# A change to a kernel

A Trainium2 kernel in Tile for eight cores. Each change is traced through the code before it is run; then its result is given, and at the end why.

## The inputs

From the reference program:

~~~python
D_MODEL = 1024
BATCH = 1
SEQ = 2048
DEPTH = 1
D_MIX = D_MODEL
HEAD_DIM = 64
W_A = D_MIX // 4
W_B = D_MIX // 4
W_C = D_MIX - W_A - W_B
N_HEADS_A = W_A // HEAD_DIM
N_Q_HEADS = W_C // HEAD_DIM
GQA_GROUP = 4
N_KV_HEADS = N_Q_HEADS // GQA_GROUP
KV_W = N_KV_HEADS * HEAD_DIM
CHUNK = 128
CONV_WIDTH = 31
CONV_PAD = CONV_WIDTH // 2
WINDOW = 128
BLOCK = 128
N_BUCKETS = 32
MAX_DISTANCE = 128
LN_EPS = 1e-5
NEG_INF = -1e30
DEEPNORM_ALPHA = (2 * DEPTH) ** 0.25
DEEPNORM_BETA = (8 * DEPTH) ** -0.25
SPLITS = (W_A, W_A, W_A,
          W_B, W_B, W_B,
          W_C, KV_W, KV_W, W_C)
D_IN = 3 * W_A + 3 * W_B + 2 * W_C + 2 * KV_W
kernel_name = 'hybrid_gmlp_conformer_swa_deepnorm'
_drawn_inputs = setup_float32
def setup_float32(seed: int = 0) -> dict:
    key = jax.random.key(0)
    ks = jax.random.split(key, 20)
    f32 = jnp.float32
    nrm = lambda k, shape: jax.random.normal(k, shape, f32)
    return {
        'x': nrm(ks[0], (BATCH, SEQ, D_MODEL)),
        'ln_in_g': 1.0 + 0.05 * nrm(ks[1], (D_MODEL,)),
        'ln_in_b': 0.02 * nrm(ks[2], (D_MODEL,)),
        'w_in': nrm(ks[3], (DEPTH, D_MODEL, D_IN)) * D_MODEL ** -0.5,
        'gmlp_ln_g': 1.0 + 0.05 * nrm(ks[4], (DEPTH, W_A)),
        'gmlp_ln_b': 0.02 * nrm(ks[5], (DEPTH, W_A)),
        'w_spatial': nrm(ks[6], (DEPTH, N_HEADS_A, CHUNK, CHUNK)) * CHUNK ** -0.5,
        'b_spatial': 1.0 + 0.1 * nrm(ks[7], (DEPTH, N_HEADS_A, CHUNK)),
        'conv_w': nrm(ks[8], (DEPTH, CONV_WIDTH, W_B)) * CONV_WIDTH ** -0.5,
        'conv_b': 0.02 * nrm(ks[9], (DEPTH, W_B)),
        'conv_ln_g': 1.0 + 0.05 * nrm(ks[10], (DEPTH, W_B)),
        'conv_ln_b': 0.02 * nrm(ks[11], (DEPTH, W_B)),
        'attn_sink': 0.5 * nrm(ks[12], (DEPTH, N_Q_HEADS)),
        'rel_bias': 0.5 * nrm(ks[13], (N_BUCKETS, N_Q_HEADS)),
        'w_out': nrm(ks[14], (DEPTH, D_MIX, D_MODEL)) * (D_MIX ** -0.5) * DEEPNORM_BETA,
        'post_ln_g': 1.0 + 0.05 * nrm(ks[15], (DEPTH, D_MODEL)),
        'post_ln_b': 0.02 * nrm(ks[16], (DEPTH, D_MODEL)),
    }
def setup_float32(seed=0):
    import zlib
    import numpy as np
    out = dict(_drawn_inputs(seed))
    spreads = {}
    factors = {'gmlp_ln_g': 8.0,
     'gmlp_ln_b': 45.328,
     'b_spatial': 5.95,
     'conv_b': 8.0,
     'conv_ln_g': 8.0,
     'conv_ln_b': 43.067,
     'attn_sink': 64.0,
     'rel_bias': 5.396,
     'post_ln_b': 2.861}
    for name, (base, spread) in spreads.items():
        noise = np.random.default_rng([zlib.crc32(name.encode()), seed]).standard_normal(out[name].shape)
        drawn = base * np.exp(spread * noise) if base else spread * noise
        out[name] = __import__('jax').numpy.asarray(drawn.astype(out[name].dtype))
    for name, factor in factors.items():
        out[name] = (out[name] * factor).astype(out[name].dtype)
    return out
def setup_inputs():
    return {k: jnp.asarray(v).astype(jnp.bfloat16) for k, v in setup_float32(0).items()}
~~~

## The kernel

This version passes the check below. Lines that stand in the diff are not repeated here, as marked.

~~~python
import contextlib
import math
import ml_dtypes
import numpy as np
import concourse.bass as bass
from concourse import mybir
from concourse.libnrt import PhysicalAddress, get_dma_mask_from_physical, logical_to_physical_core_id
F32 = mybir.dt.float32
BF = mybir.dt.bfloat16
ACT = mybir.ActivationFunctionType
OP = mybir.AluOpType
# ... lines 12 to 19 stand in the diff
    n = abs(rel)
    if n < 8:
        b = n
    else:
        v = np.float32(np.log(np.float32(n) / np.float32(8.0))) / np.float32(math.log(128 / 8)) * np.float32(8)
        b = min(8 + int(v), 15)
    return b + (16 if rel > 0 else 0)
def kernel(tc, ins, outs):
    nc = tc.nc
    out = outs[0]
    x = ins["x"][0]
    w_in = ins["w_in"][0]
    w_out = ins["w_out"][0]
    bf = ml_dtypes.bfloat16
    ident_np = np.eye(128, dtype=np.float32)
    c_np = np.zeros((128, 288), np.float32)
    c_np[:, 0:128] = ident_np
    c_np[:, 128:256] = ident_np[:, ::-1]
    c_np[:, 256:288] = np.tile(np.eye(32, dtype=np.float32), (4, 1))
    c_bf = nc.inline_tensor(c_np.astype(bf), name="cmat")
    oh = np.zeros((33, 512), np.float32)
    for j in range(511):
        rel = j - 255
        if abs(rel) <= 128:
            oh[_bucket(rel), j] = 1.0
        else:
            oh[32, j] = NEG
    oh[32, 511] = NEG
    oh_d = nc.inline_tensor(oh.astype(bf), name="onehot")
    with (
        tc.sbuf_pool(name="sb", bufs=1) as sb,
        tc.sbuf_pool(name="wk", bufs=2) as wk,
        tc.psum_pool(name="ps", bufs=1) as ps,
        tc.tile_pool(name="dr", bufs=1, space=bass.MemoryType.DRAM) as dr,
    ):
        def ptile(tag, bufs, shape, dt=F32):
            return ps.tile(shape, dt, name=tag, tag=tag, bufs=bufs)
        def pA(shape, dt=F32):
            return ptile("pA", 3, shape, dt)
        mm = nc.tensor.matmul
        order = contextlib.ExitStack()
        order.enter_context(tc.manual_schedule())
        xs = sb.tile([128, 2, 1024], BF, name="xs")
        cm = sb.tile([128, 288], BF, name="cm")
        ident = cm[:, 0:128]
        jrev = cm[:, 128:256]
        eye32 = cm[:, 256:288]
        oht = sb.tile([33, 512], BF, name="oht")
        rb = sb.tile([33, 8], BF, name="rb")
        sink = sb.tile([128, 8], BF, name="sink")
        vrow = sb.tile([32, 128], BF, name="vrow")
# ... lines 71 to 77 stand in the diff
            nc.sync.dma_start(out=wt[:, :, a:b], in_=wv[:, :, a:b])
        def frow(q, r0, nm):
            a = ins[nm]
            a = a if len(a.shape) == 1 else a[0]
            n = a.shape[0] // 128
            q.dma_start(out=vrow[r0:r0 + n, :], in_=a.rearrange("(k p) -> k p", p=128))
        for i in range(2):
            nc.sync.dma_start(out=xs[:, i, :], in_=x[i * 128:(i + 1) * 128, :])
        nc.scalar.dma_start(out=cm[:], in_=c_bf[:, :])
        frow(nc.scalar, 0, "ln_in_g")
        frow(nc.scalar, 8, "ln_in_b")
        nc.scalar.dma_start(out=rb[0:32, :], in_=ins["rel_bias"][:, :])
        nc.scalar.dma_start(out=oht[:], in_=oh_d[:, :])
        frow(nc.sync, 16, "conv_b")
        frow(nc.sync, 18, "conv_ln_g")
# ... lines 93 to 98 stand in the diff
        gl0 = sb.tile([128, 1], BF, name="gl0")
        nc.scalar.activation(gl0[:], zt0[:], ACT.Gelu_apprx_tanh)
        mhalf = sb.tile([128, 2], F32, name="mhalf")
# ... lines 102 to 230 stand in the diff
        nc.sync.dma_start(out=wo[64:128, 4:8, :], in_=w_out[768:1024].rearrange("(k p) n -> p k n", p=64))
        gpb = sb.tile([128, 2, 1024], BF, name="gpb")
        nc.sync.dma_start(out=gpb[:, 0, :], in_=ins["post_ln_g"][0].partition_broadcast(128))
        nc.sync.dma_start(out=gpb[:, 1, :], in_=ins["post_ln_b"][0].partition_broadcast(128))
        pu = fproj(0)
        ug = sb.tile([128, 2, 256], BF, name="ug")
        nc.scalar.activation(ug[:], pu[:], ACT.Gelu_apprx_tanh)
        pav = pA([128, 2, 256])
        av = sb.tile([128, 2, 256], BF, name="av")
        for c in range(2):
# ... lines 241 to 262 stand in the diff
        wsT = sb.tile([128, 4, 128], BF, name="wsT")
        nc.scalar.copy(wsT[:], pws[:])
        mvA = sb.tile([128, 2, 2], F32, name="mvA")
        for c in range(2):
            st = wk.tile([128, 6], F32, name="stv")
# ... lines 268 to 280 stand in the diff
                    w0 = 1536 + 256 * g + 64 * t
# ... lines 282 to 293 stand in the diff
                for g in range(2):
                    w0 = 2304 + 256 * g + 64 * t
                    mm(pg[64 * g:64 * g + 64, :], lhsT=wt[:, k, w0:w0 + 64], rhs=xT[:, k, :],
                       start=(k == 0), stop=(k == 7), tile_position=(0, 64 * g), skip_group_check=True)
# ... lines 298 to 448 stand in the diff
~~~

## The check

Each version is built for the chip and then run in the instruction-level simulator with its race detector on. The run must end, and the outputs must be finite and agree with the reference within bounds. A version can fail by a data race, a semaphore race, a deadlock, NaN or inf, wrong values, a read of memory that it has not written, or a refusal by the build. The simulator fills memory that was never written with NaN and refuses most reads of bytes that still belong to an earlier tile. Tile gives a tile its slot at its first write; tiles of one tag take their slots in the order in which the code first writes them, while other ready work may be reordered; a deadlock over slots is found when the kernel is built.

## Change 1, to the kernel above

~~~diff
--- before.py
+++ after.py
@@ -12,8 +12,8 @@
 NEG = -1e30
 EPS = 1e-5
 ALPHA = 2.0 ** 0.25
-SP = mybir.EngineType.SP
 POOL = mybir.EngineType.Pool
+WARM = 40
 def input_shard_spec():
     return {"x": (None, ("core_a", "core_b", "hbm"), None)}
 def _bucket(rel):
@@ -71,7 +71,13 @@
         wl = sb.tile([8, 8, 4, 32], BF, name="wl")
         wt = sb.tile([128, 8, 2816], BF, name="wt")
         wv = w_in.rearrange("(k p) n -> p k n", p=128)
+        bsr = sb.tile([1, 4, 128], BF, name="bsr")
+        wsr = sb.tile([128, 4, 128], BF, name="wsr")
+        gAb = sb.tile([128, 2, 256], BF, name="gAb")
         cw = ins["conv_w"][0]
+        one1 = sb.tile([128, 128], BF, name="one1")
+        nc.gpsimd.memset(one1[:], 1.0)
+        nc.gpsimd.memset(wl[:].rearrange("u g s c -> u (g s c)").bitcast(F32), 0.0)
         nc.vector.memset(vrow[:], 0.0)
         nc.vector.memset(rb[32:33, :], 1.0)
         def wload(a, b):
@@ -93,6 +99,9 @@
         frow(nc.sync, 20, "conv_ln_b")
         wload(2048, 2304)
         nc.scalar.dma_start(out=sink[:], in_=ins["attn_sink"][0].partition_broadcast(128))
+        for s in range(4):
+            nu = 8 if s < 3 else 7
+            nc.sync.dma_start(out=wl[0:nu, :, s, :], in_=cw[s::4].rearrange("u (g c) -> u g c", c=32))
         wload(768, 1280)
         zt0 = sb.tile([128, 1], F32, name="zt0")
         nc.vector.memset(zt0[:], 0.0)
@@ -102,129 +111,143 @@
         nc.gpsimd.memset(mhalf[:], -0.5)
         ones = sb.tile([128, 128], BF, name="ones")
         nc.gpsimd.memset(ones[:], 1.0 / 256.0)
-        one1 = sb.tile([128, 128], BF, name="one1")
-        nc.gpsimd.memset(one1[:], 1.0)
-        nc.gpsimd.memset(wl[:].rearrange("u g s c -> u (g s c)").bitcast(F32), 0.0)
-        kvy = sb.tile([128, 4, 288], BF, name="kvy")
+        kvy = sb.tile([128, 4, 290], BF, name="kvy")
         for b in (0, 3):
             nc.gpsimd.memset(kvy[:, b, :], 0.0)
-            nc.gpsimd.memset(kvy[:, b, 287:288], NEG)
-        nc.gpsimd.memset(kvy[:, 1:3, 286:288], 0.0)
-        pl = pA([8, 512])
-        mm(pl[:], lhsT=rb[:], rhs=oht[:], start=True, stop=True)
-        lin = sb.tile([8, 512], BF, name="lin")
-        nc.scalar.copy(lin[:], pl[:])
-        lind = dr.tile([8, 512], BF, name="lind")
-        nc.sync.dma_start(out=lind[:], in_=lin[:])
-        wload(0, 512)
-        bt = sb.tile([128, 8, 640], BF, name="bt")
-        la = lind[:]
-        nc.sync.dma_start(out=bt[:, :, 128:512], in_=bass.AP(la.tensor, la.offset, [[1, 128], [512, 8], [1, 384]]))
-        for s in range(4):
-            nu = 8 if s < 3 else 7
-            nc.sync.dma_start(out=wl[0:nu, :, s, :], in_=cw[s::4].rearrange("u (g c) -> u g c", c=32))
-        wload(1536, 2048)
-        bsr = sb.tile([1, 4, 128], BF, name="bsr")
-        nc.sync.dma_start(out=bsr[:], in_=ins["b_spatial"][:, :, :])
-        wsr = sb.tile([128, 4, 128], BF, name="wsr")
-        nc.sync.dma_start(out=wsr[:], in_=ins["w_spatial"][0].rearrange("h i j -> i h j"))
-        gAb = sb.tile([128, 2, 256], BF, name="gAb")
-        nc.sync.dma_start(out=gAb[:, 0, :], in_=ins["gmlp_ln_g"][0].partition_broadcast(128))
-        nc.sync.dma_start(out=gAb[:, 1, :], in_=ins["gmlp_ln_b"][0].partition_broadcast(128))
-        wload(2304, 2816)
-        xh = sb.tile([128, 2, 1024], BF, name="xh")
-        xT = sb.tile([128, 8, 256], BF, name="xT")
+            nc.gpsimd.memset(kvy[:, b, 288:290], NEG)
+        nc.gpsimd.memset(kvy[:, 1:3, 288:290], 0.0)
+        halo = [kvy[:, 0, :], kvy[:, 3, :]]
+        ots = [sb.tile([128, 8, 1024], BF, name=f"ot{c}") for c in range(2)]
+        def zero(c, q):
+            nc.gpsimd.memset(ots[c][:, q, :].bitcast(F32), 0.0)
         def rstd_of(var_ap, n, tag, eps=EPS):
             v = wk.tile([128, n], F32, name=tag + "v")
             nc.vector.tensor_scalar(v[:], var_ap, eps, None, op0=OP.add)
             r = wk.tile([128, n], F32, name=tag + "r")
             nc.gpsimd.tensor_tensor(r[:], v[:], mhalf[:, 0:n], op=OP.pow)
             return r
-        ots = [sb.tile([128, 8, 1024], BF, name=f"ot{c}") for c in range(2)]
-        def zero(c, q):
-            nc.gpsimd.memset(ots[c][:, q, :].bitcast(F32), 0.0)
-        for q in range(5):
-            zero(0, q)
-        mvs = []
-        rs_ = []
-        for i in range(2):
-            st = wk.tile([128, 2, 6], F32, name="st")
-            for h in range(2):
-                nc.vector.bn_stats(st[:, h, :], xs[:, i, h * 512:(h + 1) * 512])
-            mv = wk.tile([128, 2], F32, name="mv")
-            nc.vector.bn_aggr(mv[:], st[:])
-            rs_.append(rstd_of(mv[:, 1:2], 1, "ln"))
-            mvs.append(mv)
-        fv = sb.tile([128, 32], F32, name="fv")
-        for i in range(2):
-            nc.vector.tensor_scalar(xh[:, i, :], xs[:, i, :], mvs[i][:, 0:1], rs_[i][:, 0:1], op0=OP.subtract, op1=OP.mult)
-            if i == 0:
-                pv = pA([128, 32], BF)
-                nc.tensor.transpose(pv[:], vrow[:], ident[0:32, 0:32])
-                nc.vector.tensor_copy(fv[:], pv[:])
-        for i in range(2):
-            pt = pA([128, 8, 128], BF)
+        def phys(arm):
+            rk = arm.logical % 8
+            base = arm.logical - rk
+            return rk, [logical_to_physical_core_id(base + q, arm.node_id_4, trn_type="TRN2") for q in range(8)]
+        def width(a, b):
+            return bin(get_dma_mask_from_physical(a, b)).count("1")
+        yT = sb.tile([128, 8, 256], BF, name="yT")
+        with tc.collective(replica_groups=[list(range(8))], shared_outs=halo, sems=1, alternate_barrier_sems=True) as cc:
+            pwu = pA([128, 128])
+            for q in range(WARM):
+                mm(pwu[:], lhsT=one1[:], rhs=one1[:], start=True, stop=True)
+            pl = pA([8, 512])
+            mm(pl[:], lhsT=rb[:], rhs=oht[:], start=True, stop=True)
+            lin = sb.tile([8, 512], BF, name="lin")
+            nc.scalar.copy(lin[:], pl[:])
+            lind = dr.tile([8, 512], BF, name="lind")
+            nc.sync.dma_start(out=lind[:], in_=lin[:])
+            wload(0, 512)
+            bt = sb.tile([128, 8, 640], BF, name="bt")
+            la = lind[:]
+            nc.sync.dma_start(out=bt[:, :, 128:512], in_=bass.AP(la.tensor, la.offset, [[1, 128], [512, 8], [1, 384]]))
+            nc.sync.dma_start(out=bsr[:], in_=ins["b_spatial"][:, :, :])
+            nc.sync.dma_start(out=wsr[:], in_=ins["w_spatial"][0].rearrange("h i j -> i h j"))
+            nc.sync.dma_start(out=gAb[:, 0, :], in_=ins["gmlp_ln_g"][0].partition_broadcast(128))
+            nc.sync.dma_start(out=gAb[:, 1, :], in_=ins["gmlp_ln_b"][0].partition_broadcast(128))
+            wload(1536, 2048)
+            xh = sb.tile([128, 2, 1024], BF, name="xh")
+            xT = sb.tile([128, 8, 256], BF, name="xT")
+            for q in range(5):
+                zero(0, q)
+            mvs = []
+            rs_ = []
+            for i in range(2):
+                st = wk.tile([128, 2, 6], F32, name="st")
+                for h in range(2):
+                    nc.vector.bn_stats(st[:, h, :], xs[:, i, h * 512:(h + 1) * 512])
+                mv = wk.tile([128, 2], F32, name="mv")
+                nc.vector.bn_aggr(mv[:], st[:])
+                rs_.append(rstd_of(mv[:, 1:2], 1, "ln"))
+                mvs.append(mv)
+            fv = sb.tile([128, 32], F32, name="fv")
+            for i in range(2):
+                nc.vector.tensor_scalar(xh[:, i, :], xs[:, i, :], mvs[i][:, 0:1], rs_[i][:, 0:1], op0=OP.subtract, op1=OP.mult)
+                if i == 0:
+                    pv = pA([128, 32], BF)
+                    nc.tensor.transpose(pv[:], vrow[:], ident[0:32, 0:32])
+                    nc.vector.tensor_copy(fv[:], pv[:])
+            for i in range(2):
+                ptd = pA([128, 5, 128], BF)
+                pta = ptile("pS", 2, [128, 3, 128], BF)
+                src = [ptd[:, k, :] for k in range(5)] + [pta[:, k, :] for k in range(3)]
+                for k in (0, 5, 1, 2, 6, 3, 7, 4):
+                    nc.tensor.transpose(src[k], xh[:, i, k * 128:(k + 1) * 128], ident)
+                for k in (5, 6, 7, 0, 1, 2, 3, 4):
+                    o = xT[:, k, i * 128:(i + 1) * 128]
+                    if k > 4:
+                        nc.scalar.activation(o, src[k], ACT.Identity, bias=fv[:, 8 + k:9 + k], scale=fv[:, k:k + 1])
+                    else:
+                        nc.vector.tensor_scalar(o, src[k], fv[:, k:k + 1], fv[:, 8 + k:9 + k], op0=OP.mult, op1=OP.add)
+            nsink = sb.tile([128, 8], F32, name="nsink")
+            nc.vector.tensor_scalar(nsink[:], sink[:], -1.0, None, op0=OP.mult)
+            gbB = sb.tile([128, 4], F32, name="gbB")
+            nc.vector.tensor_scalar(gbB[:], fv[:, 18:22], 0.25 / ALPHA, None, op0=OP.mult)
+            sh = []
+            for h in range(8):
+                t = sb.tile([128, 385], F32, name=f"sh{h}")
+                nc.gpsimd.tensor_copy(t[:, 384:385], nsink[:, h:h + 1])
+                sh.append(t)
+            pw = pA([128, 8, 8], BF)
+            for g in range(8):
+                nc.tensor.transpose(pw[:, g, :], wl[:, g].rearrange("u s c -> u (s c)"), ident[0:8, 0:8])
+            wcol = sb.tile([128, 64], BF, name="wcol")
+            nc.vector.tensor_scalar(wcol[:], pw[:].rearrange("p g u -> p (g u)"), 0.5, None, op0=OP.mult)
+            w4 = sb.tile([128, 64, 32], BF, name="w4")
+            for q in range(4):
+                qs = slice(q * 16, q * 16 + 16)
+                nc.gpsimd.tensor_tensor(w4[:, qs, :], wcol[:, qs].unsqueeze(2).to_broadcast([128, 16, 32]), eye32.unsqueeze(1).to_broadcast([128, 16, 32]), op=OP.mult)
+            pvv = pA([128, 2, 128])
+            for i in range(2):
+                for k in range(8):
+                    mm(pvv[:, i, :], lhsT=xT[:, k, i * 128:(i + 1) * 128], rhs=wt[:, k, 2176:2304], start=(k == 0), stop=(k == 7))
+            nc.scalar.copy(kvy[:, 1:3, 128:256], pvv[:])
+            pk = pA([128, 2, 128])
             for k in range(8):
-                nc.tensor.transpose(pt[:, k, :], xh[:, i, k * 128:(k + 1) * 128], ident)
-            for k in range(8):
-                o = xT[:, k, i * 128:(i + 1) * 128]
-                if k in (1, 4, 6):
-                    nc.scalar.activation(o, pt[:, k, :], ACT.Identity, bias=fv[:, 8 + k:9 + k], scale=fv[:, k:k + 1])
-                else:
-                    nc.vector.tensor_scalar(o, pt[:, k, :], fv[:, k:k + 1], fv[:, 8 + k:9 + k], op0=OP.mult, op1=OP.add)
-        pvv = pA([128, 2, 128])
-        for i in range(2):
-            for k in range(8):
-                mm(pvv[:, i, :], lhsT=xT[:, k, i * 128:(i + 1) * 128], rhs=wt[:, k, 2176:2304], start=(k == 0), stop=(k == 7))
-        nc.scalar.copy(kvy[:, 1:3, 128:256], pvv[:])
-        pk = pA([128, 2, 128])
-        for k in range(8):
-            mm(pk[:].rearrange("p a b -> p (a b)"), lhsT=wt[:, k, 2048:2176], rhs=xT[:, k, :], start=(k == 0), stop=(k == 7))
-        nc.vector.tensor_copy(kvy[:, 1:3, 0:128], pk[:])
-        def fproj(w0):
-            p = pA([128, 2, 256])
-            for ct in range(2):
-                for k in range(8):
-                    mm(p[:, ct, :], lhsT=wt[:, k, w0 + ct * 128:w0 + ct * 128 + 128], rhs=xT[:, k, :], start=(k == 0), stop=(k == 7))
-            return p
-        y = sb.tile([128, 2, 288], BF, name="y")
-        nc.vector.memset(y[:, :, 286:288], 0.0)
-        pb = fproj(1024)
-        pa = fproj(768)
-        thb = wk.tile([128, 2, 256], BF, name="tha")
-        nc.scalar.activation(thb[:], pb[:], ACT.Tanh, scale=0.5)
-        nc.vector.scalar_tensor_tensor(y[:, :, 15:271], thb[:], 1.0, pa[:], op0=OP.add, op1=OP.mult)
-        nc.gpsimd.tensor_copy(kvy[:, 1, 256:286].rearrange("p (a b) -> p a b", a=2), y[:, :, 15:30])
-        nc.gpsimd.tensor_copy(kvy[:, 2, 256:286].rearrange("p (a b) -> p a b", a=2), y[:, :, 256:271])
-        for q in range(11):
-            zero(*divmod(q + 5, 8))
-        halo = [kvy[:, 0, :], kvy[:, 3, :]]
-        with tc.collective(replica_groups=[list(range(8))], shared_outs=halo, sems=1, alternate_barrier_sems=True) as cc:
+                mm(pk[:].rearrange("p a b -> p (a b)"), lhsT=wt[:, k, 2048:2176], rhs=xT[:, k, :], start=(k == 0), stop=(k == 7))
+            nc.vector.tensor_copy(kvy[:, 1:3, 0:128], pk[:])
+            def fproj(w0):
+                p = pA([128, 2, 256])
+                for ct in range(2):
+                    for k in range(8):
+                        mm(p[:, ct, :], lhsT=wt[:, k, w0 + ct * 128:w0 + ct * 128 + 128], rhs=xT[:, k, :], start=(k == 0), stop=(k == 7))
+                return p
+            y = sb.tile([128, 2, 256], BF, name="y")
+            pb = fproj(1024)
+            pa = fproj(768)
+            thb = wk.tile([128, 2, 256], BF, name="tha")
+            nc.scalar.activation(thb[:], pb[:], ACT.Tanh, scale=0.5)
+            for b, a0 in ((1, 0), (2, 240)):
+                nc.vector.scalar_tensor_tensor(kvy[:, b, 256:288].rearrange("p (a b) -> p a b", a=2), thb[:, :, a0:a0 + 16], 1.0, pa[:, :, a0:a0 + 16], op0=OP.add, op1=OP.mult)
+            nc.vector.scalar_tensor_tensor(y[:], thb[:], 1.0, pa[:], op0=OP.add, op1=OP.mult)
             for arm in tc.SwitchCoreId([POOL]):
-                rk = arm.logical % 8
-                base = arm.logical - rk
-                ph = [logical_to_physical_core_id(base + q, arm.node_id_4, trn_type="TRN2") for q in range(8)]
+                rk, ph = phys(arm)
                 inc = 0
                 for nb, dst, src in ((rk - 1, 0, 1), (rk + 1, 3, 2)):
                     if 0 <= nb < 8:
                         pa_ = PhysicalAddress.from_phys(ph[nb], node_id=arm.node_id_4)
                         cc.remote_dma(kvy[:, dst, :], kvy[:, src, :], remote_sem=cc.sems[0], pid=pa_.pnc, routing_id=pa_.rid,
                                       dma_engine_mask=get_dma_mask_from_physical(arm.pa.phys, ph[nb]))
-                        inc += bin(get_dma_mask_from_physical(ph[nb], ph[rk])).count("1")
+                        inc += width(ph[nb], ph[rk])
                 cc.wait_inc(cc.sems[0], inc, acquire=halo)
-        nc.gpsimd.tensor_copy(y[:, :, 0:15], kvy[:, 3, 256:286].rearrange("p (a b) -> p a b", a=2))
-        nc.gpsimd.tensor_copy(y[:, :, 271:286], kvy[:, 0, 256:286].rearrange("p (a b) -> p a b", a=2))
-        flg = sb.tile([128, 2], F32, name="flg")
-        nc.gpsimd.tensor_copy(flg[:, 0:1], kvy[:, 0, 287:288])
-        nc.gpsimd.tensor_copy(flg[:, 1:2], kvy[:, 3, 287:288])
         yd = dr.tile([256, 288], BF, name="yd")
-        nc.sync.dma_start(out=yd[:].rearrange("(t p) n -> p t n", p=128), in_=y[:])
+        ydv = yd[:].rearrange("(t p) n -> p t n", p=128)
+        nc.sync.dma_start(out=ydv[:, :, 15:271], in_=y[:])
+        nc.sync.dma_start(out=ydv[:, :, 0:15], in_=kvy[:, 3, 256:288].rearrange("p (a b) -> p a b", a=2)[:, :, 1:16])
+        nc.sync.dma_start(out=ydv[:, :, 271:287], in_=kvy[:, 0, 256:288].rearrange("p (a b) -> p a b", a=2))
         wload(512, 768)
-        wload(1280, 1536)
         y4 = sb.tile([128, 8, 284], BF, name="y4")
         ya_ = yd[:]
         for s in range(4):
             nc.sync.dma_start(out=y4[32 * s:32 * s + 32], in_=bass.AP(ya_.tensor, ya_.offset + s, [[288, 32], [288 * 32, 8], [1, 284]]))
+        wload(1280, 1536)
+        wload(2304, 2816)
         wo = sb.tile([128, 8, 1024], BF, name="wo")
         nc.sync.dma_start(out=wo[:, 0:4, :], in_=w_out[0:512].rearrange("(k p) n -> p k n", p=128))
         nc.sync.dma_start(out=wo[0:64, 4:8, :], in_=w_out[512:768].rearrange("(k p) n -> p k n", p=64))
@@ -241,22 +264,7 @@
             for k in range(8):
                 mm(pav[:, c, :], lhsT=xT[:, k, c * 128:(c + 1) * 128], rhs=wt[:, k, 256:512], start=(k == 0), stop=(k == 7))
         nc.scalar.activation(av[:], pav[:], ACT.Gelu_apprx_tanh)
-        nsink = sb.tile([128, 8], F32, name="nsink")
-        nc.vector.tensor_scalar(nsink[:], sink[:], -1.0, None, op0=OP.mult)
-        sh = []
-        for h in range(8):
-            t = sb.tile([128, 385], F32, name=f"sh{h}")
-            nc.gpsimd.tensor_copy(t[:, 384:385], nsink[:, h:h + 1])
-            sh.append(t)
-        pw = pA([128, 8, 8], BF)
-        for g in range(8):
-            nc.tensor.transpose(pw[:, g, :], wl[:, g].rearrange("u s c -> u (s c)"), ident[0:8, 0:8])
-        wcol = sb.tile([128, 64], BF, name="wcol")
-        nc.vector.tensor_scalar(wcol[:], pw[:].rearrange("p g u -> p (g u)"), 0.5, None, op0=OP.mult)
-        w4 = sb.tile([128, 64, 32], BF, name="w4")
-        for q in range(4):
-            qs = slice(q * 16, q * 16 + 16)
-            nc.gpsimd.tensor_tensor(w4[:, qs, :], wcol[:, qs].unsqueeze(2).to_broadcast([128, 16, 32]), eye32.unsqueeze(1).to_broadcast([128, 16, 32]), op=OP.mult)
+        nc.scalar.activation(gl0[:], zt0[:], ACT.Exp)
         pws = pA([128, 4, 128], BF)
         for h in range(4):
             nc.tensor.transpose(pws[:, h, :], wsr[:, h, :], ident)
@@ -268,13 +276,8 @@
             nc.vector.bn_stats(st[:], av[:, c, :])
             nc.vector.bn_aggr(mvA[:, c, :], st[:])
         rA = rstd_of(mvA[:, :, 1], 2, "lv")
-        vg = sb.tile([128, 2, 256], BF, name="vg")
-        for c in range(2):
-            nc.vector.tensor_scalar(vg[:, c, :], av[:, c, :], mvA[:, c, 0:1], rA[:, c:c + 1], op0=OP.subtract, op1=OP.mult)
-        nc.gpsimd.tensor_tensor(vg[:], vg[:], gAb[:, 0:1, :].to_broadcast([128, 2, 256]), op=OP.mult)
-        nc.gpsimd.tensor_tensor(vg[:], vg[:], gAb[:, 1:2, :].to_broadcast([128, 2, 256]), op=OP.add)
         qT = sb.tile([128, 4, 2, 128], BF, name="qT")
-        for t in range(4):
+        def qproj(t):
             pq = pA([128, 2, 128])
             for k in range(8):
                 for g in range(2):
@@ -282,12 +285,65 @@
                     mm(pq[64 * g:64 * g + 64].rearrange("p a b -> p (a b)"), lhsT=wt[:, k, w0:w0 + 64], rhs=xT[:, k, :],
                        start=(k == 0), stop=(k == 7), tile_position=(0, 64 * g), skip_group_check=True)
             nc.scalar.activation(qT[:, t, :, ::-1], pq[:], ACT.Copy, scale=0.125)
-        order.close()
-        order.enter_context(tc.manual_schedule(engines={SP}))
+        flg = sb.tile([128, 2], F32, name="flg")
+        nc.gpsimd.tensor_copy(flg[:, 0:1], kvy[:, 0, 288:289])
+        nc.gpsimd.tensor_copy(flg[:, 1:2], kvy[:, 3, 288:289])
+        vg = sb.tile([128, 2, 256], BF, name="vg")
+        qproj(0)
         nc.vector.tensor_scalar(bt[:, :, 512:640], bt[:, :, 128:256], flg[:, 1:2], None, op0=OP.add)
-        nc.vector.tensor_scalar(bt[:, :, 0:128], bt[:, :, 384:512], flg[:, 0:1], None, op0=OP.add)
-        yT = sb.tile([128, 8, 256], BF, name="yT")
+        for c in range(2):
+            nc.vector.tensor_scalar(vg[:, c, :], av[:, c, :], mvA[:, c, 0:1], rA[:, c:c + 1], op0=OP.subtract, op1=OP.mult)
+        nc.gpsimd.tensor_tensor(vg[:], vg[:], gAb[:, 0:1, :].to_broadcast([128, 2, 256]), op=OP.mult)
+        nc.gpsimd.tensor_tensor(vg[:], vg[:], gAb[:, 1:2, :].to_broadcast([128, 2, 256]), op=OP.add)
         cgs = sb.tile([128, 4, 256], BF, name="cgs")
+        jobs = [(c, t) for c in range(2) for t in range(4)]
+        stt = {}
+        def S(j):
+            c, t = jobs[j]
+            w0 = 1 - c
+            b0 = 256 * (1 - c)
+            nm = wk.tile([128, 2], F32, name="nm", bufs=3)
+            rs = wk.tile([128, 2], F32, name="rs", bufs=3)
+            p_sb = wk.tile([128, 2, 385], BF, name="p_sb", bufs=3)
+            pss = []
+            for g in range(2):
+                p = ptile("pS", 2, [128, 3, 128])
+                pss.append(p)
+                mm(p[:], lhsT=qT[64 * g:64 * g + 64, t, c, :], rhs=kvy[64 * g:64 * g + 64, w0:w0 + 3, 0:128], start=True, stop=True)
+            for g in range(2):
+                h = t + 4 * g
+                nc.vector.tensor_tensor_reduce(sh[h][:, 0:384], pss[g][:].rearrange("p a b -> p (a b)"), bt[:, h, b0:b0 + 384], -1.0, nsink[:, h:h + 1], OP.add, OP.min, nm[:, g:g + 1])
+                nc.scalar.activation(p_sb[:, g, :], sh[h][:], ACT.Exp, bias=nm[:, g:g + 1], scale=-1.0, accum_out=rs[:, g:g + 1])
+            stt[j] = [p_sb, rs]
+        def D(j, eng=None):
+            rc = wk.tile([128, 2], F32, name="rc", bufs=3)
+            nc.vector.reciprocal(rc[:], stt[j][1][:])
+            dg = wk.tile([128, 2, 128], BF, name="dg", bufs=3)
+            for g in range(2):
+                (eng or nc.gpsimd).tensor_scalar(dg[:, g, :], jrev, rc[:, g:g + 1], None, op0=OP.mult)
+            stt[j].append(dg)
+        def P(j, both_act=False):
+            p_sb, rs, dg = stt[j]
+            pTs = wk.tile([128, 2, 3, 128], BF, name="pTs", bufs=2)
+            pT = [ptile("pT", 2, [128, 3, 128]) for g in range(2)]
+            for g in range(2):
+                for kb in range(3):
+                    mm(pT[g][:, kb, :], lhsT=p_sb[:, g, kb * 128:(kb + 1) * 128], rhs=dg[:, g, :], start=True, stop=True)
+            if both_act:
+                nc.scalar.copy(pTs[:, 0], pT[0][:])
+            else:
+                nc.vector.tensor_copy(pTs[:, 0], pT[0][:])
+            nc.scalar.copy(pTs[:, 1], pT[1][:])
+            stt[j] = pTs
+        def V(j):
+            c, t = jobs[j]
+            pTs = stt[j]
+            po = ptile("pO", 1, [128, 128])
+            for kb in range(3):
+                for g in range(2):
+                    mm(po[64 * g:64 * g + 64, :], lhsT=kvy[:, 1 - c + kb, 128 + 64 * g:192 + 64 * g], rhs=pTs[:, g, kb, :],
+                       start=(kb == 0), stop=(kb == 2), tile_position=(0, 64 * g), skip_group_check=True)
+            nc.vector.scalar_tensor_tensor(yT[:, 4 + t, c * 128:(c + 1) * 128], po[:], 0.5 / ALPHA, cgs[:, t, c * 128:(c + 1) * 128], op0=OP.mult, op1=OP.mult)
         def cgate(t):
             pg = pA([128, 256])
             for k in range(8):
@@ -298,151 +354,193 @@
             th = wk.tile([128, 256], BF, name="thg")
             nc.scalar.activation(th[:], pg[:], ACT.Tanh, scale=0.5)
             nc.vector.scalar_tensor_tensor(cgs[:, t, :], th[:], 1.0, pg[:], op0=OP.add, op1=OP.mult)
-        def attn(c, t):
-            w0 = 1 if c == 0 else 0
-            b0 = 256 if c == 0 else 0
-            nm = wk.tile([128, 2], F32, name="nm", bufs=4)
-            rs = wk.tile([128, 2], F32, name="rs", bufs=4)
-            p_sb = wk.tile([128, 2, 385], BF, name="p_sb", bufs=3)
-            for g in range(2):
-                h = t + 4 * g
-                pss = ptile("pS", 2, [128, 3, 128])
-                mm(pss[:], lhsT=qT[64 * g:64 * g + 64, t, c, :], rhs=kvy[64 * g:64 * g + 64, w0:w0 + 3, 0:128], start=True, stop=True)
-                nc.vector.tensor_tensor_reduce(sh[h][:, 0:384], pss[:].rearrange("p a b -> p (a b)"), bt[:, h, b0:b0 + 384], -1.0, nsink[:, h:h + 1], OP.add, OP.min, nm[:, g:g + 1])
-                nc.scalar.activation(p_sb[:, g, :], sh[h][:], ACT.Exp, bias=nm[:, g:g + 1], scale=-1.0, accum_out=rs[:, g:g + 1])
-            rc = wk.tile([128, 2], F32, name="rc", bufs=4)
-            nc.vector.reciprocal(rc[:], rs[:])
-            pTs = wk.tile([128, 2, 3, 128], BF, name="pTs", bufs=2)
-            for g in range(2):
-                dg = wk.tile([128, 128], BF, name="dg", bufs=4)
-                nc.vector.tensor_scalar(dg[:], jrev, rc[:, g:g + 1], None, op0=OP.mult)
-                pT = ptile("pT", 2, [128, 3, 128])
-                for kb in range(3):
-                    mm(pT[:, kb, :], lhsT=p_sb[:, g, kb * 128:(kb + 1) * 128], rhs=dg[:], start=True, stop=True)
-                if g == 0:
-                    nc.vector.tensor_copy(pTs[:, g], pT[:])
-                else:
-                    nc.scalar.copy(pTs[:, g], pT[:])
-            po = ptile("pO", 1, [128, 128])
-            for kb in range(3):
-                for g in range(2):
-                    mm(po[64 * g:64 * g + 64, :], lhsT=kvy[:, w0 + kb, 128 + 64 * g:192 + 64 * g], rhs=pTs[:, g, kb, :],
-                       start=(kb == 0), stop=(kb == 2), tile_position=(0, 64 * g), skip_group_check=True)
-            if c == 0:
-                cgate(t)
-            nc.vector.scalar_tensor_tensor(yT[:, 4 + t, c * 128:(c + 1) * 128], po[:], 0.5 / ALPHA, cgs[:, t, c * 128:(c + 1) * 128], op0=OP.mult, op1=OP.mult)
+        agT = sb.tile([128, 2, 256], BF, name="agT")
+        bgT = sb.tile([128, 2, 256], BF, name="bgT")
+        gu = sb.tile([128, 2, 256], BF, name="gu")
         def gate(w0, dst):
             pg = fproj(w0)
             th = wk.tile([128, 2, 256], BF, name="tha")
             nc.scalar.activation(th[:], pg[:], ACT.Tanh, scale=0.5)
             nc.vector.scalar_tensor_tensor(dst[:], th[:], 1.0, pg[:], op0=OP.add, op1=OP.mult)
-        attn(0, 0)
-        attn(0, 1)
-        bgT = sb.tile([128, 2, 256], BF, name="bgT")
-        gate(1280, bgT)
-        pc = pA([128, 2, 256])
-        for ct in range(2):
-            for u in range(8):
-                for i in range(4):
-                    g = ct * 4 + i
-                    mm(pc[32 * i:32 * i + 32, ct, :], lhsT=w4[:, g * 8 + u, :], rhs=y4[:, g, 4 * u:4 * u + 256],
-                       start=(u == 0), stop=(u == 7), tile_position=(0, 32 * i), skip_group_check=True)
+        def spatial():
+            psp = pA([128, 2, 256])
+            for ct in range(2):
+                for c in range(2):
+                    for hf in range(2):
+                        h = 2 * ct + hf
+                        o = psp[64 * hf:64 * hf + 64, ct, c * 128:(c + 1) * 128]
+                        mm(o, lhsT=vg[:, c, h * 64:(h + 1) * 64], rhs=wsT[:, h, :], start=True, stop=False, tile_position=(0, 64 * hf), skip_group_check=True)
+                        mm(o, lhsT=one1[0:1, 0:64], rhs=bsr[0:1, h, :], start=False, stop=True, tile_position=(0, 64 * hf), skip_group_check=True)
+            nc.vector.scalar_tensor_tensor(yT[:, 0:2, :], psp[:], 0.5 / ALPHA, gu[:], op0=OP.mult, op1=OP.mult)
         cv = sb.tile([128, 2, 256], BF, name="cv")
-        for ct in range(2):
-            nc.scalar.activation(cv[:, ct, :], pc[:, ct, :], ACT.Identity, bias=fv[:, 16 + ct:17 + ct])
-        pm = pA([128, 256])
-        for ct in range(2):
-            mm(pm[:], lhsT=ones[:], rhs=cv[:, ct, :], start=(ct == 0), stop=(ct == 1))
         cc_ = sb.tile([128, 2, 256], BF, name="cc_")
-        nc.vector.tensor_tensor(cc_[:], cv[:], pm[:].unsqueeze(1).to_broadcast([128, 2, 256]), op=OP.subtract)
         sq = sb.tile([128, 2, 256], BF, name="sq")
-        nc.scalar.activation(sq[:], cc_[:], ACT.Square)
-        pvr = pA([128, 2])
-        for c in range(2):
+        dB = sb.tile([128, 2, 128], BF, name="dB")
+        cn = sb.tile([128, 2, 256], BF, name="cn")
+        zb = sb.tile([128, 2, 256], BF, name="zb")
+        sz = sb.tile([128, 2, 256], BF, name="sz")
+        def conv():
+            pc = pA([128, 2, 256])
             for ct in range(2):
-                mm(pvr[:, c:c + 1], lhsT=sq[:, ct, c * 128:(c + 1) * 128], rhs=ones[:, 0:1], start=(ct == 0), stop=(ct == 1))
-        rB = rstd_of(pvr[:], 2, "cvr")
-        dB = sb.tile([128, 2, 128], BF, name="dB")
-        for c in range(2):
-            nc.vector.tensor_scalar(dB[:, c, :], ident, rB[:, c:c + 1], None, op0=OP.mult)
-        prb = pA([128, 256])
-        mm(prb[:], lhsT=one1[:], rhs=dB[:].rearrange("p a b -> p (a b)"), start=True, stop=True)
-        cn = sb.tile([128, 2, 256], BF, name="cn")
-        nc.vector.tensor_tensor(cn[:], cc_[:], prb[:].unsqueeze(1).to_broadcast([128, 2, 256]), op=OP.mult)
-        gbB = sb.tile([128, 4], F32, name="gbB")
-        nc.vector.tensor_scalar(gbB[:], fv[:, 18:22], 0.25 / ALPHA, None, op0=OP.mult)
-        zb = sb.tile([128, 2, 256], BF, name="zb")
-        for ct in range(2):
-            nc.vector.tensor_scalar(zb[:, ct, :], cn[:, ct, :], gbB[:, ct:ct + 1], gbB[:, 2 + ct:3 + ct], op0=OP.mult, op1=OP.add)
-        th = wk.tile([128, 2, 256], BF, name="tha")
-        nc.scalar.activation(th[:], zb[:], ACT.Tanh, scale=2.0 * ALPHA)
-        sz = sb.tile([128, 2, 256], BF, name="sz")
-        nc.vector.scalar_tensor_tensor(sz[:], th[:], 1.0, zb[:], op0=OP.add, op1=OP.mult)
-        nc.vector.tensor_tensor(yT[:, 2:4, :], sz[:], bgT[:], op=OP.mult)
-        attn(0, 2)
-        agT = sb.tile([128, 2, 256], BF, name="agT")
-        gate(512, agT)
-        gu = sb.tile([128, 2, 256], BF, name="gu")
-        nc.gpsimd.tensor_tensor(gu[:], ug[:], agT[:], op=OP.mult)
-        psp = pA([128, 2, 256])
-        for ct in range(2):
+                for u in range(8):
+                    for i in range(4):
+                        g = ct * 4 + i
+                        mm(pc[32 * i:32 * i + 32, ct, :], lhsT=w4[:, g * 8 + u, :], rhs=y4[:, g, 4 * u:4 * u + 256],
+                           start=(u == 0), stop=(u == 7), tile_position=(0, 32 * i), skip_group_check=True)
+            for ct in range(2):
+                nc.scalar.activation(cv[:, ct, :], pc[:, ct, :], ACT.Identity, bias=fv[:, 16 + ct:17 + ct])
+        def bmean():
+            pm = pA([128, 256])
+            for ct in range(2):
+                mm(pm[:], lhsT=ones[:], rhs=cv[:, ct, :], start=(ct == 0), stop=(ct == 1))
+            nc.vector.tensor_tensor(cc_[:], cv[:], pm[:].unsqueeze(1).to_broadcast([128, 2, 256]), op=OP.subtract)
+            nc.scalar.activation(sq[:], cc_[:], ACT.Square)
+        def bvar():
+            pvr = pA([128, 2])
             for c in range(2):
-                for hf in range(2):
-                    h = 2 * ct + hf
-                    o = psp[64 * hf:64 * hf + 64, ct, c * 128:(c + 1) * 128]
-                    mm(o, lhsT=vg[:, c, h * 64:(h + 1) * 64], rhs=wsT[:, h, :], start=True, stop=False, tile_position=(0, 64 * hf), skip_group_check=True)
-                    mm(o, lhsT=one1[0:1, 0:64], rhs=bsr[0:1, h, :], start=False, stop=True, tile_position=(0, 64 * hf), skip_group_check=True)
-        nc.vector.scalar_tensor_tensor(yT[:, 0:2, :], psp[:], 0.5 / ALPHA, gu[:], op0=OP.mult, op1=OP.mult)
-        attn(0, 3)
-        def outproj(c):
-            pz = []
-            for n in range(2):
-                pzn = pA([128, 512])
-                pz.append(pzn)
-                for k in range(4):
-                    mm(pzn[:], lhsT=yT[:, k, c * 128:(c + 1) * 128], rhs=wo[:, k, n * 512:(n + 1) * 512], start=(k == 0), stop=False, skip_group_check=True)
-                for k in range(4):
-                    mm(pzn[:, k * 128:(k + 1) * 128], lhsT=xT[:, 4 * n + k, c * 128:(c + 1) * 128], rhs=ident, start=False, stop=False, skip_group_check=True)
-            for k in range(4, 8):
-                for n in range(2):
-                    mm(pz[n][:], lhsT=yT[:, k, c * 128:(c + 1) * 128], rhs=wo[:, k, n * 512:(n + 1) * 512], start=False, stop=(k == 7), skip_group_check=True)
+                for ct in range(2):
+                    mm(pvr[:, c:c + 1], lhsT=sq[:, ct, c * 128:(c + 1) * 128], rhs=ones[:, 0:1], start=(ct == 0), stop=(ct == 1))
+            rB = rstd_of(pvr[:], 2, "cvr")
+            for c in range(2):
+                nc.gpsimd.tensor_scalar(dB[:, c, :], ident, rB[:, c:c + 1], None, op0=OP.mult)
+        def bnorm():
+            prb = pA([128, 256])
+            mm(prb[:], lhsT=one1[:], rhs=dB[:].rearrange("p a b -> p (a b)"), start=True, stop=True)
+            nc.vector.tensor_tensor(cn[:], cc_[:], prb[:].unsqueeze(1).to_broadcast([128, 2, 256]), op=OP.mult)
+            for ct in range(2):
+                nc.vector.tensor_scalar(zb[:, ct, :], cn[:, ct, :], gbB[:, ct:ct + 1], gbB[:, 2 + ct:3 + ct], op0=OP.mult, op1=OP.add)
+            th = wk.tile([128, 2, 256], BF, name="tha")
+            nc.scalar.activation(th[:], zb[:], ACT.Tanh, scale=2.0 * ALPHA)
+            stt["th"] = th
+        def bout():
+            nc.vector.scalar_tensor_tensor(sz[:], stt["th"][:], 1.0, zb[:], op0=OP.add, op1=OP.mult)
+            nc.vector.tensor_tensor(yT[:, 2:4, :], sz[:], bgT[:], op=OP.mult)
+        pz = {}
+        def opk(c, n, ks, stop=False):
+            if (c, n) not in pz:
+                pz[c, n] = pA([128, 512])
+                first = True
+            else:
+                first = False
+            for k in ks:
+                mm(pz[c, n][:], lhsT=yT[:, k, c * 128:(c + 1) * 128], rhs=wo[:, k, n * 512:(n + 1) * 512], start=first, stop=(stop and k == ks[-1]), skip_group_check=True)
+                first = False
+        def opr(c, n):
+            for k in range(4):
+                mm(pz[c, n][:, k * 128:(k + 1) * 128], lhsT=xT[:, 4 * n + k, c * 128:(c + 1) * 128], rhs=ident, start=False, stop=False, skip_group_check=True)
+        zos = [sb.tile([128, 1024], BF, name=f"zo{c}") for c in range(2)]
+        def zstats(c):
             st = wk.tile([128, 2, 6], F32, name="stz")
             for n in range(2):
-                nc.vector.bn_stats(st[:, n, :], pz[n][:])
+                nc.vector.bn_stats(st[:, n, :], pz[c, n][:])
             mv = wk.tile([128, 2], F32, name="mvz")
             nc.vector.bn_aggr(mv[:], st[:])
             r = rstd_of(mv[:, 1:2], 1, "lz", eps=EPS / (ALPHA * ALPHA))
+            return mv, r
+        def nmr_of(mv, r):
             nmr = wk.tile([128, 1], F32, name="nmr")
             nc.vector.scalar_tensor_tensor(nmr[:], mv[:, 0:1], -1.0, r[:], op0=OP.mult, op1=OP.mult)
-            zo = sb.tile([128, 1024], BF, name=f"zo{c}")
+            return nmr
+        def zhalf(c, n, mv, r, nmr, eng):
+            sl = slice(n * 512, (n + 1) * 512)
             zt = wk.tile([128, 512], BF, name="zt")
-            nc.scalar.activation(zt[:], pz[1][:], ACT.Identity, bias=nmr[:, 0:1], scale=r[:, 0:1])
+            nc.scalar.activation(zt[:], pz[c, n][:], ACT.Identity, bias=nmr[:, 0:1], scale=r[:, 0:1])
+            zw = wk.tile([128, 512], BF, name="zw")
+            eng.tensor_tensor(zw[:], zt[:], gpb[:, 0, sl], op=OP.mult)
+            eng.tensor_tensor(zos[c][:, sl], zw[:], gpb[:, 1, sl], op=OP.add)
+        def zhalf_dve(c, n, mv, r):
+            sl = slice(n * 512, (n + 1) * 512)
             zu = wk.tile([128, 512], BF, name="zu")
-            nc.vector.scalar_tensor_tensor(zu[:], pz[0][:], mv[:, 0:1], gpb[:, 0, 0:512], op0=OP.subtract, op1=OP.mult)
-            nc.vector.scalar_tensor_tensor(zo[:, 0:512], zu[:], r[:, 0:1], gpb[:, 1, 0:512], op0=OP.mult, op1=OP.add)
-            zw = wk.tile([128, 512], BF, name="zw")
-            nc.vector.tensor_tensor(zw[:], zt[:], gpb[:, 0, 512:1024], op=OP.mult)
-            nc.vector.tensor_tensor(zo[:, 512:1024], zw[:], gpb[:, 1, 512:1024], op=OP.add)
-            return zo
+            nc.vector.scalar_tensor_tensor(zu[:], pz[c, n][:], mv[:, 0:1], gpb[:, 0, sl], op0=OP.subtract, op1=OP.mult)
+            nc.vector.scalar_tensor_tensor(zos[c][:, sl], zu[:], r[:, 0:1], gpb[:, 1, sl], op0=OP.mult, op1=OP.add)
         ov = out[0].rearrange("(r c p) d -> p r c d", p=128, c=2)
+        def send(cc, c, a, b, sem):
+            for arm in tc.SwitchCoreId([POOL]):
+                rk, ph = phys(arm)
+                dst = PhysicalAddress.from_phys(ph[0], node_id=arm.node_id_4)
+                cc.remote_dma(ots[c][:, rk, a:b], zos[c][:, a:b], remote_sem=sem, pid=dst.pnc, routing_id=dst.rid,
+                              dma_engine_mask=get_dma_mask_from_physical(arm.pa.phys, ph[0]))
+                if rk == 0:
+                    cc.wait_inc(sem, sum(width(q, ph[0]) for q in ph), acquire=[ots[c][:, :, a:b]])
+            nc.sync.dma_start(out=ov[:, :, c, a:b], in_=ots[c][:, :, a:b])
+        S(0)
+        qproj(1)
+        S(1)
+        D(0)
+        nc.vector.tensor_scalar(bt[:, :, 0:128], bt[:, :, 384:512], flg[:, 0:1], None, op0=OP.add)
+        qproj(2)
+        P(0)
+        qproj(3)
+        S(2)
+        D(1)
+        gate(512, agT)
+        nc.gpsimd.tensor_tensor(gu[:], ug[:], agT[:], op=OP.mult)
+        P(1)
+        conv()
+        S(3)
+        D(2)
+        cgate(0)
+        V(0)
+        P(2)
+        bmean()
+        cgate(1)
+        V(1)
+        S(4)
+        D(3)
+        bvar()
+        spatial()
+        gate(1280, bgT)
+        P(3)
+        cgate(2)
+        V(2)
+        for q in range(11):
+            zero(*divmod(q + 5, 8))
+        S(5)
+        D(4)
+        bnorm()
+        cgate(3)
+        V(3)
+        P(4)
+        for n in range(2):
+            opk(0, n, (0, 1))
+            opr(0, n)
         with tc.collective(replica_groups=[list(range(8))], shared_outs=[t[:] for t in ots], sems=3, alternate_barrier_sems=True) as cc:
-            def send(zo, c, a, b, sem):
-                for arm in tc.SwitchCoreId([POOL]):
-                    rk = arm.logical % 8
-                    base = arm.logical - rk
-                    ph = [logical_to_physical_core_id(base + q, arm.node_id_4, trn_type="TRN2") for q in range(8)]
-                    dst = PhysicalAddress.from_phys(ph[0], node_id=arm.node_id_4)
-                    cc.remote_dma(ots[c][:, rk, a:b], zo[:, a:b], remote_sem=sem, pid=dst.pnc, routing_id=dst.rid,
-                                  dma_engine_mask=get_dma_mask_from_physical(arm.pa.phys, ph[0]))
-                    if rk == 0:
-                        inc = sum(bin(get_dma_mask_from_physical(q, ph[0])).count("1") for q in ph)
-                        cc.wait_inc(sem, inc, acquire=[ots[c][:, :, a:b]])
-                nc.sync.dma_start(out=ov[:, :, c, a:b], in_=ots[c][:, :, a:b])
-            zo = outproj(0)
-            send(zo, 0, 0, 1024, cc.sems[0])
-            for t in range(4):
-                attn(1, t)
-            zo = outproj(1)
-            send(zo, 1, 0, 512, cc.sems[1])
-            send(zo, 1, 512, 1024, cc.sems[2])
+            S(6)
+            D(5)
+            bout()
+            V(4)
+            for n in range(2):
+                opk(0, n, (4, 5))
+            P(5)
+            S(7)
+            D(6)
+            for n in range(2):
+                opk(0, n, (6, 7))
+            V(5)
+            for n in range(2):
+                opk(0, n, (2, 3), stop=True)
+            P(6)
+            D(7)
+            mv, r = zstats(0)
+            opk(1, 0, (0, 1, 2, 3))
+            opr(1, 0)
+            P(7)
+            nmr = nmr_of(mv, r)
+            zhalf(0, 0, mv, r, nmr, nc.vector)
+            zhalf(0, 1, mv, r, nmr, nc.gpsimd)
+            V(6)
+            opk(1, 0, (4, 5, 6))
+            V(7)
+            opk(1, 1, (0, 1, 2, 3))
+            opr(1, 1)
+            send(cc, 0, 0, 1024, cc.sems[0])
+            opk(1, 1, (4, 5, 6))
+            opk(1, 0, (7,), stop=True)
+            opk(1, 1, (7,), stop=True)
+            mv, r = zstats(1)
+            nmr = nmr_of(mv, r)
+            zhalf_dve(1, 0, mv, r)
+            zhalf(1, 1, mv, r, nmr, nc.vector)
+            send(cc, 1, 0, 512, cc.sems[1])
+            send(cc, 1, 512, 1024, cc.sems[2])
         order.close()
~~~

### Trace

1. Hunks in order.
   - Header: `SP` goes, `WARM = 40` comes.
   - Setup: `bsr`, `wsr`, `gAb`, `one1` and the `wl` memset move up. The `wl` loads move up.
   - `kvy` grows from 288 to 290 columns, with the flag moving from 287 to 288:290.
   - The first collective opens before the projections. It now holds 40 warm matmuls (`pwu`, tag pA), the layer norm, the transposes split over pA and pS, and the v, k and y projections.
   - The conv halo goes from `kvy` straight to DRAM `yd`.
   - `nsink`, `sh`, `w4` and `gbB` move up. An Exp on `gl0` is added.
   - Attention splits into S, D, P and V. The conv and its norm become functions, the output projection is split into smaller ones, and they and the gates are called in an interleaved order.
   - `dg` and `dB` move to gpsimd, `zero` is split 5 and 11, and `manual_schedule()` now covers every engine to the end.

2. Do all 290 columns of the sent blocks have a writer? Blocks 1 and 2: `kvy[:, 1:3, 0:128]` from `pk`, `128:256` from `pvv`, `256:288` from the loop `((1, 0), (2, 240))` (2 × 16 columns), and `288:290` from the 0.0 memset. Blocks 0 and 3 are memset whole, then NEG at 288:290, all before the collective opens. `flg` reads 288:289: NEG on the edge cores, the neighbour's 0 elsewhere. Every byte has a writer.

3. Does the 16-column halo land properly? Rank rk sends block 1 to rk-1's block 0, and block 2 to rk+1's block 3. So block 3 holds the left neighbour's columns 240..255. `[:, :, 1:16]` takes 241..255 into `yd` columns 0..14. Block 0 holds the right neighbour's columns 0..15, put at 271..286. With `y` at 15..270, columns 0..286 are written and 287 is not. The `y4` read spans s to s+283, so s=3 ends at 286. Column 287 is never read, which closes the unwritten-memory question. Column 286 meets only tap 31 (s=3, u=7), whose weight stays at the `wl` memset's 0 because `nu = 7` there.

4. Who orders the halo reads after arrival? The old code read on gpsimd, the waiting engine; now the SP queue, PE and gpsimd read. `cc.wait_inc(cc.sems[0], inc, acquire=halo)` names both blocks as acquired, so later reads on any engine depend on it. PE already read these blocks in the earlier `attn`. `inc` is the same mask count through `width`. The three writes of `yd` come before the `y4` loads and overlap them, so the loads wait on their completions.

5. Could a neighbour write block 0 or 3 before its memset, now that the collective opens early? Both memsets and the NEG columns precede the `with tc.collective(...)` line and the blocks are named in `shared_outs`, the order the collective is built on. Inside it, local writes touch only blocks 1 and 2. For `ots`, the five zeros (0,0..4) and eleven zeros `divmod(q + 5, 8)` = (0,5)..(1,7) all precede the second collective: 16 of 16.

6. PSUM: 3 pA + 2 pS + 2 pT + 1 pO = 8 banks. Does pA ever need a fourth slot whose release is written later?
   - `pwu` ends after its matmuls. `ptd` takes one slot per i and `pta` one pS slot, both drained before the next i.
   - `pb` and `pa` make two.
   - From `opk(0, n, (0, 1))`, two are held until `zhalf(0, 0)` and `zhalf(0, 1)`; `opk(1, 0, ...)` takes the third.
   - Between those, S, P and V use other tags, while `prb` and cgate(3)'s `pg` came earlier.
   - `opk(1, 1, ...)` comes after both zhalf calls, so a slot is free. No cycle.

7. The wk rings, by hand. The order is S0 S1 D0 P0 S2 D1 P1 S3 D2 V0 P2 V1 S4 D3 P3 V2 S5 D4 V3 P4 S6 D5 V4 P5 S7 D6 V5 P6 D7 P7 V6 V7.
   - `pTs` has 2: P2 needs V0 (before it), P4 needs V2, P6 needs V4, P7 needs V5, all earlier.
   - `p_sb` has 3: S3 needs P0, S5 needs P2, S7 needs P4; held.
   - `rs` is freed in D, `dg` in P, both within three.
   - `pS`: both score tiles are reduced inside their own S. `pT`: both copied inside P.
   - `tha`: `thb`, two gates, then bnorm's tile read in bout; never over 2.

   All edges point backward in the written order, so full manual order on each engine makes no cycle.

8. Are values ready where read?
   - S0 needs `qproj(0)` and `bt` 512:640, written just before. S1 follows `qproj(1)`; S2 and S3 follow `qproj(3)`.
   - S4 reads `bt` 0:384, of which 0:128 is written after D(0).
   - V0..V3 each follow their `cgate`.
   - `opk(0, n, (0, 1))` follows `spatial()`; `(4, 5)` follows V1; `(6, 7)` follows V3; `(2, 3)` follows `bout()`.
   - For c=1, `(4, 5, 6)` follows V6 and `(7,)` follows V7.

9. Accumulation flags: `opk` starts only the first matmul of each `pz`, a full bank to itself. `opr` and later calls use start=False, so they add. The Trainium skill's PSUM page states that a flagged first matmul clears that bank's written bits and later ones add; nothing else starts in that bank meanwhile. `bvar` starts its second column after the first has finished, and clearing bits leaves the data.

10. New operands. The gpsimd work in D, `dB` and `zhalf` uses `jrev`, `rc`, `ident`, `zt`, `gpb`: all SBUF, as the PSUM page's ban on that engine demands. `rB` comes from `rstd_of(pvr[:])`, whose PSUM read is on vector. The halo product has one PSUM input, `pa`, with `thb` in SBUF. `one1` is memset before the warm matmuls. `wl` is memset before its loads, with overlap tracked.

11. Cross-core: rank 0's Pool blocks in `send` for c=0 until all ranks send it. Each rank's send depends on its own `zos[0]` and the earlier halo exchange. Rank 0's later `rstd_of` on Pool then runs. No rank's first send needs another's second, so nothing circles. SBUF changes: `dg` grows by 512 bytes while `y` shrinks by 128; small.

12. No fault followed through. The riskiest new access is the direct DMA of received halo columns to `yd`, with column 287 unwritten; `acquire=halo` and the 286 upper bound of the `y4` read close it. What remains open is how the collective behaves with so much work inside it, which the lines do not contradict. The forecast is that the version should pass.

Verdict before the run: it passes the check (chance of passing: 82 in 100).

### Result

The version passed the check.

## Why change 1 passed

A near version read memory that it had not written, or went out of bounds:

~~~text
concourse.bass_interp.WorkerFailure: Worker process crashed during simulation: 1 (exit code 1), 2 (exit code 1), 3 (exit code 1), 4 (exit code 1), 5 (exit code 1), 6 (exit code 1), 7 (exit code 1), 8 (exit code 1)
Worker 1 raised RuntimeError: Attempt to read data for sbuf tensor y4_1801 (id: 53) accessed memory that's partially uninitialized
(The other workers' errors are in this exception's `raised`, and on stderr.)
~~~

From that version to this one:

~~~diff
--- before.py
+++ after.py
@@ -112,9 +112,9 @@
         ones = sb.tile([128, 128], BF, name="ones")
         nc.gpsimd.memset(ones[:], 1.0 / 256.0)
-        kvy = sb.tile([128, 4, 288], BF, name="kvy")
+        kvy = sb.tile([128, 4, 290], BF, name="kvy")
         for b in (0, 3):
             nc.gpsimd.memset(kvy[:, b, :], 0.0)
-            nc.gpsimd.memset(kvy[:, b, 287:288], NEG)
-        nc.gpsimd.memset(kvy[:, 1:3, 286:288], 0.0)
+            nc.gpsimd.memset(kvy[:, b, 288:290], NEG)
+        nc.gpsimd.memset(kvy[:, 1:3, 288:290], 0.0)
         halo = [kvy[:, 0, :], kvy[:, 3, :]]
         ots = [sb.tile([128, 8, 1024], BF, name=f"ot{c}") for c in range(2)]
@@ -224,6 +224,6 @@
             thb = wk.tile([128, 2, 256], BF, name="tha")
             nc.scalar.activation(thb[:], pb[:], ACT.Tanh, scale=0.5)
-            for b, a0 in ((1, 0), (2, 241)):
-                nc.vector.scalar_tensor_tensor(kvy[:, b, 256:286].rearrange("p (a b) -> p a b", a=2), thb[:, :, a0:a0 + 15], 1.0, pa[:, :, a0:a0 + 15], op0=OP.add, op1=OP.mult)
+            for b, a0 in ((1, 0), (2, 240)):
+                nc.vector.scalar_tensor_tensor(kvy[:, b, 256:288].rearrange("p (a b) -> p a b", a=2), thb[:, :, a0:a0 + 16], 1.0, pa[:, :, a0:a0 + 16], op0=OP.add, op1=OP.mult)
             nc.vector.scalar_tensor_tensor(y[:], thb[:], 1.0, pa[:], op0=OP.add, op1=OP.mult)
             for arm in tc.SwitchCoreId([POOL]):
@@ -240,12 +240,11 @@
         ydv = yd[:].rearrange("(t p) n -> p t n", p=128)
         nc.sync.dma_start(out=ydv[:, :, 15:271], in_=y[:])
-        nc.sync.dma_start(out=ydv[:, :, 0:15], in_=kvy[:, 3, 256:286].rearrange("p (a b) -> p a b", a=2))
-        nc.sync.dma_start(out=ydv[:, :, 271:286], in_=kvy[:, 0, 256:286].rearrange("p (a b) -> p a b", a=2))
+        nc.sync.dma_start(out=ydv[:, :, 0:15], in_=kvy[:, 3, 256:288].rearrange("p (a b) -> p a b", a=2)[:, :, 1:16])
+        nc.sync.dma_start(out=ydv[:, :, 271:287], in_=kvy[:, 0, 256:288].rearrange("p (a b) -> p a b", a=2))
         wload(512, 768)
         y4 = sb.tile([128, 8, 284], BF, name="y4")
         ya_ = yd[:]
         for s in range(4):
-            n4 = 284 if s < 3 else 283
-            nc.sync.dma_start(out=y4[32 * s:32 * s + 32, :, 0:n4], in_=bass.AP(ya_.tensor, ya_.offset + s, [[288, 32], [288 * 32, 8], [1, n4]]))
+            nc.sync.dma_start(out=y4[32 * s:32 * s + 32], in_=bass.AP(ya_.tensor, ya_.offset + s, [[288, 32], [288 * 32, 8], [1, 284]]))
         wload(1280, 1536)
         wload(2304, 2816)
@@ -288,6 +287,6 @@
             nc.scalar.activation(qT[:, t, :, ::-1], pq[:], ACT.Copy, scale=0.125)
         flg = sb.tile([128, 2], F32, name="flg")
-        nc.gpsimd.tensor_copy(flg[:, 0:1], kvy[:, 0, 287:288])
-        nc.gpsimd.tensor_copy(flg[:, 1:2], kvy[:, 3, 287:288])
+        nc.gpsimd.tensor_copy(flg[:, 0:1], kvy[:, 0, 288:289])
+        nc.gpsimd.tensor_copy(flg[:, 1:2], kvy[:, 3, 288:289])
         vg = sb.tile([128, 2, 256], BF, name="vg")
         qproj(0)
~~~

The riskiest place is the conv's read of `y4`. `y4[:, g, 4 * u:4 * u + 256]` at `u = 7` covers columns 28 to 283 on all 128 partitions. Group `s` loads `yd` columns `s` to `s + 283`, so `s = 3` ends at 286. In the earlier kernel `nc.vector.memset(y[:, :, 286:288], 0.0)` supplied that column. The change removes the padded `y` and must supply it otherwise.

It does: the halo carries 16 columns per half, and `ydv[:, :, 271:287]` writes up to 286. The `y4` load then covers all 284 columns. Column 286 meets only tap 31, whose weight stays zero (`nu` is 7 for `s = 3`, over the `wl` memset), so a finite value there adds nothing.

The near version sent 15 columns, wrote `yd` only to 285 and loaded `n4 = 283` columns for `s = 3`. Column 283 of `y4` on partitions 96 to 127 was never written. The message names `y4_1801` as "partially uninitialized"; the reader is the conv matmul at `u = 7`, since `conv` alone reads `y4` and only that slice reaches column 283. The check fails this read of memory that was never written, and the matmul reads the whole slice it is given, zero weight or not. The flag moves to 288:290 because 286 and 287 now hold halo.

On a chip. No chip run of this version is shown, and a pass in the simulator leaves that open.

The trace in hindsight. Step 3 decided it: it carries the load to column 286 and finds its writer, though it leaves the matmul's own span, 28 to 283, unsaid. Step 11 is false: "Rank 0's Pool blocks in `send`". `cc.wait_inc` there has no `block_collective`, so it holds no engine; rank 0's later accesses to the acquired `ots` slice wait. Step 4's "gpsimd, the waiting engine" errs alike; its conclusion stands, since `acquire=halo` makes this core's later accesses to the blocks wait. Step 1 lists "`zero` is split 5 and 11" as altered, but the removed lines split it the same way. Step 5 guesses with "the order the collective is built on". The pass settles, for the simulator, step 12's doubt about work inside the collective.

To carry over. When a padded buffer is replaced by piecewise writes, compute the last column that the final matmul slice reads in each partition group, zero-weight taps included, and find the line that writes it.
